# A change to a kernel

A Trainium2 kernel in raw Bass. Each change is traced through the code before it is run; then its result is given, and at the end why.

## The inputs

From the reference program:

~~~python
D_MODEL = 1024
BATCH = 1
SEQ = 512
DEPTH = 1
GRID_W = 64
N_Q_HEADS = 16
N_KV_HEADS = 4
HEAD_DIM = 64
ROPE_THETA = 10000.0
Q_BLOCK = 128
SSD_EXPAND = 2
D_INNER = SSD_EXPAND * D_MODEL
SSD_HEAD_DIM = 64
N_SSD_HEADS = D_INNER // SSD_HEAD_DIM
N_SSD_GROUPS = 4
D_STATE = 128
D_CONV = 5
CHUNK = 128
D_FF = 4 * D_MODEL
EPS = 1e-6
ATTN_Q_DIM = N_Q_HEADS * HEAD_DIM
ATTN_KV_DIM = N_KV_HEADS * HEAD_DIM
CONV_DIM = D_INNER + 2 * N_SSD_GROUPS * D_STATE
D_IN_PROJ = ATTN_Q_DIM + 2 * ATTN_KV_DIM + CONV_DIM + D_INNER + 2 * N_SSD_HEADS + 2 * D_MODEL
DEPTH_2 = 2
N_A = max(1, DEPTH_2 // 2)
N_B = DEPTH_2 - N_A
D_RNN = 1280
RNN_BLOCKS = 10
RNN_BW = D_RNN // RNN_BLOCKS
CONV_WIDTH = 4
LRU_C = 8.0
N_HEADS = 8
QK_NOPE = 128
QK_ROPE = 64
V_DIM = 128
KV_RANK = 256
Q_RANK = 384
ATTN_SCALE = (QK_NOPE + QK_ROPE) ** -0.5
_drawn_inputs = setup_inputs
def setup_inputs(seed=0):
    out = dict(first_inputs(seed))
    for name, value in second_inputs(seed + 1).items():
        if name != "x":
            out[name + "_2"] = value
    return out
def setup_inputs(seed=0):
    import zlib
    import numpy as np
    out = dict(_drawn_inputs(seed))
    spreads = {}
    factors = {'norm1_w': 8.0,
     'norm2_w': 5.822,
     'q_norm_w': 8.0,
     'k_norm_w': 8.0,
     'conv_b': 8.0,
     'ssd_D': 8.0,
     'ssd_norm_w': 8.0,
     'norm_a_2': 4.027,
     'b_rg_2': 8.0,
     'b_ig_2': 8.0,
     'norm_kv_2': 8.0,
     'kv_norm_2': 8.0,
     'norm_b_2': 8.0,
     'q_norm_2': 8.0,
     'final_norm_2': 2.839}
    for name, (base, spread) in spreads.items():
        noise = np.random.default_rng([zlib.crc32(name.encode()), seed]).standard_normal(out[name].shape)
        drawn = base * np.exp(spread * noise) if base else spread * noise
        out[name] = __import__('jax').numpy.asarray(drawn.astype(out[name].dtype))
    for name, factor in factors.items():
        out[name] = (out[name] * factor).astype(out[name].dtype)
    return out
~~~

## The kernel

This version passes the check below. Parts that the changes do not touch are left out, as marked.

~~~python
from contextlib import ExitStack
import concourse.bass as bass
from concourse import mybir
F32 = mybir.dt.float32
F32R = mybir.dt.float32r
BF16 = mybir.dt.bfloat16
ALU = mybir.AluOpType
ACT = mybir.ActivationFunctionType
AX = mybir.AxisListType.X
P = 128
D_MODEL, SEQ = 1024, 512
N_Q, N_KV, HD = 16, 4, 64
D_INNER, N_GROUPS, D_STATE, N_SSD = 2048, 4, 128, 32
D_FF = 4096
D_RNN, RNN_BLOCKS = 1280, 10
N_HEADS, QK_NOPE, QK_ROPE, V_DIM, KV_RANK, Q_RANK = 8, 128, 64, 128, 256, 384
EPS = 1e-6
LRU_C = 8.0
LOG_TERMS = 8
KT = D_MODEL // P
NCH = SEQ // P
PAIRS = D_INNER // P
PPG = PAIRS // N_GROUPS
QT = N_Q * HD // P
Q_RING = 6
KVT = N_KV * HD // P
FQ = D_FF // D_MODEL
RT = D_RNN // P
RNN_LAG = 2
XB = RNN_LAG + 1
# ... lines 31 to 40 stand in the diff
PCOL, _n = {}, 0
for _name, _w in _PRM:
    PCOL[_name] = (_n, _w)
    _n += _w
N_PRM = _n
CONV_TILES = 24
QK = [(kind, t) for t in range(QT) for kind in ("k", "q") if kind == "q" or t < KVT]
QK_AT = {name: j for j, name in enumerate(QK)}
def between(i):
    g, pg = i // PPG, i % PPG
    names = []
    if i + 1 < PAIRS:
        names.append(("xs", i + 1))
    if g + 1 < N_GROUPS and pg >= 2:
        names.append(("B" if pg == 2 else "C", g + 1))
    if g:
        names += [("so", g - 1, m) for m in range(pg * KT // PPG, (pg + 1) * KT // PPG)]
    if i + 1 < PAIRS:
        names.append(("z", i + 1))
    return names
def rnn_steps():
    steps = []
    for n in range(RT + RNN_LAG):
        if n >= RNN_HALF + RNN_LAG:
            steps.append(("gt", n - RNN_HALF - RNN_LAG))
        if n < RT:
            steps.append(("xb", n))
        if n >= RNN_LAG:
            steps.append(("gates", n - RNN_LAG))
    return steps + [("gt", n) for n in range(RT - RNN_HALF, RT)]
RNN_STEPS = rnn_steps()
def plan():
    order, tiles, at = [], {}, 0
    def tile(name, blocks, advance=True):
        nonlocal at
        tiles[name] = (len(tiles), at, blocks)
        if advance:
            at += blocks
            order.append((name, blocks))
    def values_of(g):
        for c in range(NCH):
            tile(("vh", g, c), VHEADS * CKT, advance=(c == NCH - 1))
    tile(("B", 0), KT)
    tile(("C", 0), KT)
    tile(("dt",), KT)
    tile(("xs", 0), KT)
    tile(("z", 0), KT)
    for i in range(PAIRS):
        for name in between(i):
            tile(name, PPG if name[0] == "so" else KT)
    for m in range(KT):
        tile(("so", N_GROUPS - 1, m), PPG)
    for name in QK[:KVT + 1]:
# ... lines 94 to 127 left out
    for h in range(1, N_HEADS):
# ... lines 129 to 131 left out
        if h + 1 < N_HEADS:
# ... lines 133 to 137 left out
    if at % BPS:
        order.append(("pad", BPS - at % BPS))
        at += BPS - at % BPS
    return tiles, order, at // BPS
TILES, ORDER, N_SLABS = plan()
MIXER = ("dt", "B", "C", "xs", "z", "so")
# ... lines 144 to 146 left out
for _name in TILES:
    _ring = (0, 1, 7) if _name[0] in MIXER else (0, 1) if _name[0] in NARROW else \
        (0, 1, 2) if _name[0] in LATENT else (0, 1, 3, 4, 5, 6)
    _b = _ring[_turn % len(_ring)]
    BANK_OF[_name] = (_b, _used[_b])
    _used[_b] += 1
    _turn += 1
CONV = [n for n in TILES if n[0] in ("B", "C", "xs")]
CONV_AT = {n: q for q, n in enumerate(CONV)}
NORMS = ([("n1", KT), ("ssd", PAIRS)] + [(name, 1) for name in QK] + [("n2", KT), ("na", KT), ("nkv", KT), ("ckv", CKT), ("cq", CQT), ("fin", KT)])
NORM_AT, STAT_AT, _n = {}, {}, 0
for _j, (_name, _w) in enumerate(NORMS):
    NORM_AT[_name], STAT_AT[_name] = _j, (_n, _w)
    _n += _w
POOLED = ("ssd", "n2", "na", "nkv", "fin")
POOL_AT, SUM_AT, SQ_USED, _p, _s = {}, {}, [], 0, 0
for _name, _w in NORMS:
    POOL_AT[_name] = _p
    for _k in range(_w):
        if _name in POOLED and _k < _w - 1:
            _p += _k > 0
            SQ_USED.append(("pool", max(_p, POOL_AT[_name] + 1)))
        else:
            _s += 1
            SQ_USED.append(("pe", _s))
    SUM_AT[_name] = _s
ADA_W = 2 * D_MODEL
ADA_G = 3
ADA_RING = 5
SWAP = [i ^ 16 for i in range(32)]
def slab_of(name):
    return TILES[name][1] // BPS
LAST_TILE = {}
for _name in TILES:
    _, _at, _b = TILES[_name]
    for _s in range(_at // BPS, (_at + _b - 1) // BPS + 1):
        LAST_TILE[_s] = TILES[_name][0]
class Steps:
    def __init__(self, eng, sem):
        self.eng, self.sem, self.n = eng, sem, 0
    def __call__(self, ins):
        ins.then_inc(self.sem, 1)
        self.n += 1
    def settle(self):
        self.eng.wait_ge(self.sem, self.n)
def build(nc, d):
    with ExitStack() as ctx:
        stack = [ctx]
        def sb(name, shape, dt=F32):
            return stack[-1].enter_context(nc.sbuf_tensor(name, shape, dt))
        def sem(name):
            return ctx.enter_context(nc.semaphore(name))
        class Arena:
            def __enter__(self):
                stack.append(ExitStack())
# ... lines 202 to 208 stand in the diff
        aH, aL = sb("a_hi", [P, KT, SEQ], F32R), sb("a_lo", [P, KT, SEQ], F32R)
        bH, bL = sb("b_hi", [P, KT, SEQ], F32R), sb("b_lo", [P, KT, SEQ], F32R)
        prm = sb("params", [P, N_PRM])
        cst = sb("consts", [P, 5 * P])
        cstb = sb("consts_bf16", [P, 3 * P], BF16)
        tbc = sb("dt_bias_and_A_log", [P, 4 * N_SSD])
        small = sb("small", [P, 320])
        t = [sb(f"tmp{i}", [P, SEQ]) for i in range(6)]
        sq = [sb(f"sq{i}", [P, SEQ]) for i in range(2)]
        sq_sum = sb("square_sum", [P, SEQ])
        std, rstd, rs_ssd = sb("std", [P, SEQ]), sb("rstd", [P, SEQ]), sb("rstd_ssd", [P, SEQ])
        ident, trif, trib, ones, blk64 = (cst[:, i * P:(i + 1) * P] for i in range(5))
        identb, mask_kq, mask_qk = (cstb[:, i * P:(i + 1) * P] for i in range(3))
        def col(name, i=0, n=1):
            a = PCOL[name][0] + i
            return prm[:, a:a + n]
        modc, gain1, gain2 = small[:, 0:48], small[:, 48:56], small[:, 56:64]
        csl, cth, eps = small[:, 64:72], small[:, 72:80], small[:, 80:81]
        w05, cwh, hbr = small[:, 82:98], small[:, 98:242], small[:, 242:262]
        nsp, lt = small[:, 262:272], small[:, 272:312]
        nsp2 = lt[:, 0:RT]
        mx = [small[:, 312:316], small[:, 316:320]]
        with Arena():
            piece = [sb(f"ada_piece{b}", [P, ADA_W]) for b in range(ADA_RING)]
            acc = sb("ada_acc", [P, ADA_W])
        with Arena():
            csB = sb("cs_rows", [P, 4, SEQ])
            Ex = sb("C_decayed", [P, 4, SEQ])
            Dm = sb("M", [P, 4, SEQ])
            XS = [sb(n, [P, NCH, P]) for n in ("X_state_f", "X_state_b", "X_f", "X_b")]
            BF = [sb(f"B_feat{b}", [P, SEQ]) for b in range(2)]
            CF = [sb(f"C_feat{b}", [P, SEQ]) for b in range(2)]
            BT = sb("B_tok", [P, NCH, P])
            CB = [sb(n, [P, SEQ]) for n in ("CB_f", "CB_b")]
            prev = sb("states", [P, 2, 3, P])
            xsF = [sb(f"x_feat{b}", [P, SEQ]) for b in range(2)]
            R2 = 2 * N_SSD
            dtT, csT, aT, wS, decB, dtw = (sb(n, [P, NCH, R2]) for n in ("dt", "cs", "a", "dt_decay", "chunk_decay",
                                                                          "dt_work"))
            dtx = sb("dt_work2", [P, NCH, R2])
            dtF = Dm[0:R2, 1, :]
            csF = Dm[0:R2, 0, :]
        with Arena():
            rope1 = sb("rope1_table", [P, 2, SEQ])
            kH = [sb(f"k_hi{g}", [HD + 1, SEQ], F32R) for g in range(N_KV)]
            kL = [sb(f"k_lo{g}", [HD + 1, SEQ], F32R) for g in range(N_KV)]
            qH = [sb(f"q_hi{b}", [HD + 1, SEQ], F32R) for b in range(Q_RING)]
            qL = [sb(f"q_lo{b}", [HD + 1, SEQ], F32R) for b in range(Q_RING)]
            vv = sb("v_and_ones", [P, NCH, N_KV, P])
            PT = sb("probs", [P, NCH, SEQ])
            sums = sq_sum
        with Arena():
            cH, cL = sb("c_hi", [P, KT, SEQ], F32R), sb("c_lo", [P, KT, SEQ], F32R)
            piece2 = [sb(f"ada2_piece{b}", [P, ADA_W]) for b in range(2)]
            acc2 = sb("ada2_acc", [P, ADA_W])
        with Arena():
            xacc = [sb(f"xb_conv{b}", [P, SEQ]) for b in range(XB)]
            xH = [sb(f"xb_hi{b}", [P, SEQ], F32R) for b in range(XB)]
            xL = [sb(f"xb_lo{b}", [P, SEQ], F32R) for b in range(XB)]
            t2 = sb("tanh_half_log_a", [P, RT, SEQ])
            xbi = sb("gated_x", [P, RT, SEQ])
            yH = [sb(f"y_hi{b}", [P, SEQ], F32R) for b in range(RT - KT)]
            yL = [sb(f"y_lo{b}", [P, SEQ], F32R) for b in range(RT - KT)]
            root_v = [sb(f"root{b}", [P, SEQ]) for b in range(2)]
            sil = [sb(f"gate_silu{b}", [P, SEQ]) for b in range(2)]
            scan, yF = std, sb("y_full", [P, SEQ])
        with Arena():
            rope2 = rs_ssd
            ckH, ckL = sb("ckv_hi", [P, CKT, SEQ], F32R), sb("ckv_lo", [P, CKT, SEQ], F32R)
            cqH, cqL = sb("cq_hi", [P, CQT, SEQ], F32R), sb("cq_lo", [P, CQT, SEQ], F32R)
            krH, krL = sb("krope_hi", [QK_ROPE + 1, SEQ], F32R), sb("krope_lo", [QK_ROPE + 1, SEQ], F32R)
            qrH = [sb(f"qrope_hi{b}", [QK_ROPE + 1, SEQ], F32R) for b in range(2)]
            qrL = [sb(f"qrope_lo{b}", [QK_ROPE + 1, SEQ], F32R) for b in range(2)]
            knH, knL, qnH, qnL = ([sb(f"{n}{b}", [P, SEQ], F32R) for b in range(2)]
                                  for n in ("knope_hi", "knope_lo", "qnope_hi", "qnope_lo"))
            vm = sb("v_tok", [P, NCH, VHEADS, V_DIM])
            krZ = sb("krope_for_max", [QK_ROPE + 1, SEQ], F32R)
            rstd_kv, gate_x3, den_sum = (sb(n, [P, SEQ]) for n in ("rstd_kv", "gate_third", "prob_sum"))
            G = [t[4], t[5], gate_x3]
            PT2 = sb("probs2", [P, NCH, SEQ])
            ckf = PT2[:, 0:CQT, :]
        bank = [ctx.enter_context(nc.psum_tensor(f"bank{i}", [P, SEQ], F32)) for i in range(8)]
        PST = bank[2]
        XT, STF, STB, YP = bank[3:7]
        M, S, OP, DEN = bank[3:5], bank[5:7], bank[7], bank[4]
        ADA = bank[7]
# ... lines 295 to 301 stand in the diff
        v_step, a_step = sem("vector_step"), sem("scalar_step")
        vec_prep = sem("vector_prep")
        ada_in, ada2_in = ([sem(f"{n}{b}") for b in range(w)] for n, w in (("ada_in", ADA_RING), ("ada2_in", 2)))
        ada_acc, ada_red, mod_ready = sem("ada_added"), sem("ada_reduced"), sem("mod_ready")
        c_th = sem("silu_c")
        sq_ready, stat_mm, std_ready, rstd_ready = sem("square"), sem("square_summed"), sem("std"), sem("rstd")
        sq_added = sem("squares_added")
        nfull = sem("normed")
        hiA, hiB, hiC, hiY, hiK, hiX = (sem(f"hi_{n}") for n in "ABCYKX")
        rdyA, rdyB, rdyC, rdyY, rdyK, rdyX = (sem(f"ready_{n}") for n in "ABCYKX")
        dt_turned = sem("dt_turned")
        sp_x, sp_e = sem("softplus_arg"), sem("softplus_exp")
        a_ready, cs_done, cs_ev, tot_e, cs_sb, cs_dram = (sem(n) for n in ("dt_a", "cs_psum", "cs_tok", "decay_arg",
                                                                           "cs_rows_sb", "cs_rows_dram"))
        wdec, decb = sem("decay_state"), sem("decay_chunk")
        csb_in, e_ready, ed_ready = sem("cs_in"), sem("C_decay"), sem("M_exp")
        conv_th, conv_done, z_th = sem("conv_tanh"), sem("conv_done"), sem("z_tanh")
        xt_done, xs_sc, bt_done, bt_ev, cb_done, cb_ev = (sem(n) for n in ("x_turned", "x_scaled", "B_turned", "B_tok",
                                                                           "CB_psum", "CB_masked"))
        m_ready, ce_ready, st_done, rec_done = sem("M_ready"), sem("CE_ready"), sem("states_psum"), sem("states_run")
        y_done, y_ev, yz_ready = sem("y_psum"), sem("y_out"), sem("y_gated")
        k_ready, q_ready, fills = sem("k_ready"), sem("q_ready"), sem("fills")
        swapped, rot_step, rope_done = sem("halves_swapped"), sem("rotation_product"), sem("roped")
        qk_done, exp_done, pv_done, o_ev = sem("scores"), sem("probs"), sem("pv"), sem("attn_out")
        pair_ready = sem("attn_pair")
        mx_done, mx_red, rows_done, row_ready = sem("max_scores"), sem("max_taken"), sem("max_row"), sem("max_row_in_q")
        mrg = sem("merged")
        lam_e, lam_l = sem("lam_exp"), sem("lam_ln")
        c20, rg_th, ig_th, t2_done, xbi_done, s_done, xbs_done = (sem(n) for n in (
            "conv2_first", "rg_tanh", "ig_tanh", "tanh_half", "gated_x", "sqrt_done", "gated_x_scaled"))
        xb_scaled, gt_scaled = sem("xb_scaled"), sem("gt_scaled")
        p_ready, a_exp, am1_done = sem("decay_variance"), sem("decay"), sem("decay_minus_one")
        g_th, y2_ready = sem("gate_tanh"), sem("y2_ready")
        ck_x = sem("c_normed")
        kr_ready, kn_hi, qr_ready, qn_hi, gh_th = (sem(n) for n in (
            "krope", "kn_hi", "qrope", "qn_hi", "gate2_tanh"))
        qk2, exp2, pv2, o2, mxd2, mxr2, rows2, row2, yb = (sem(n) for n in (
            "scores2", "probs2", "pv2", "attn2_out", "max2_scores", "max2_taken", "max2_row", "max2_row_in_q", "attn2_gated"))
        fin_ready = sem("final_ready")
        lat_scaled, gh_scaled = sem("latent_scaled"), sem("gate2_scaled")
        den_added, den_done = sem("probs_added"), sem("denominator")
        rope2_in = sem("rope2_in")
        def wait_tile(eng, name):
            eng.wait_ge(gemm_done, TILES[name][0] + 1)
        def wait_evac(eng, name):
            b, used = BANK_OF[name]
            eng.wait_ge(evac[b], used + 1)
        def gb(name):
            return bank[BANK_OF[name][0]]
        def inc_evac(ins, name):
            ins.then_inc(evac[BANK_OF[name][0]], 1)
        def inverses(norm):
            j = NORM_AT[norm]
            return j - (j > NORM_AT["ssd"])
        def r32(ap):
            return ap.bitcast(F32)
        block = ctx.enter_context(nc.Block())
        @block.sync
        def _(sp):
            for n, dst in (("prm", prm), ("cst", cst), ("cstb", cstb), ("tb", tbc)):
                src = d[n].partition_broadcast(P) if n == "tb" else d[n]
                sp.dma_start(dst[:, :], src).then_inc(s_in, 16)
            for p in range(KT):
                if p >= ADA_RING:
                    sp.wait_ge(ada_acc, p - ADA_RING + 1)
# ... lines 367 to 383 stand in the diff
            sp.wait_ge(s_out, 16 * KT)
        @block.gpsimd
        def _(pool):
            def fill_attention():
                parts = [(vv[:, :, :, HD:P], 1.0)]
                for g in range(N_KV):
                    parts += [(r32(kH[g][HD:HD + 1, :]), 1.0), (r32(kL[g][HD:HD + 1, :]), 0.0)]
                parts += [(r32(qL[b][HD:HD + 1, :]), 0.0) for b in range(Q_RING)]
                for n, (part, value) in enumerate(parts):
                    nc.gpsimd.memset(part, value).then_inc(fills, 1)
                    pool.wait_ge(fills, n + 1)
            def add_square(norm, k):
                n, step = STAT_AT[norm][0] + k, POOL_AT[norm] + k - 1
                pool.wait_ge(sq_ready, n + 1)
                if k == 1:
                    at = POOLED.index(norm)
                    if at:
                        pool.wait_ge(stat_mm, SUM_AT[POOLED[at - 1]])
                    first = sq[(n - 1) % 2]
                else:
                    pool.wait_ge(sq_added, step)
                    first = sq_sum
# ... lines 406 to 416 stand in the diff
                    pool.wait_ge(den_done, h)
                nc.gpsimd.tensor_tensor(den_sum[:, P:SEQ], PT2[:, 0, P:SEQ], PT2[:, 1, P:SEQ], ALU.add).then_inc(den_added, 1)
                for c in range(2, NCH):
                    pool.wait_ge(exp2, NCH * h + c + 1)
                    pool.wait_ge(den_added, (NCH - 1) * h + c - 1)
                    nc.gpsimd.tensor_tensor(den_sum[:, c * P:SEQ], den_sum[:, c * P:SEQ], PT2[:, c, c * P:SEQ], ALU.add)\
                        .then_inc(den_added, 1)
# ... lines 424 to 430 stand in the diff
                pool.wait_ge(s_rope, 16)
                pool.wait_ge(swapped, j + 1)
                nc.gpsimd.tensor_tensor(t[3][:, :], t[j % 2][:, :], rope1[:, 0, :], ALU.mult).then_inc(rot_step, 1)
                nc.gpsimd.tensor_tensor(t[2][:, :], t[2][:, :], rope1[:, 1, :], ALU.mult).then_inc(rot_step, 1)
                pool.wait_ge(rot_step, 2 * (j + 1))
                nc.gpsimd.tensor_tensor(t[3][:, :], t[3][:, :], t[2][:, :], ALU.add).then_inc(rope_done, 1)
# ... lines 437 to 445 stand in the diff
                for name in turns.get(s, ()):
                    rotate(name)
                for norm, k in squares.get(s, ()):
                    add_square(norm, k)
                for h in heads.get(s, ()):
                    add_probs(h)
                if s == fill_at:
# ... lines 453 to 466 stand in the diff
        def _(act):
            a = Steps(act, a_step)
            A = nc.scalar.activation
            state = {"hi": 0}
# ... lines 471 to 480 stand in the diff
                wait_tile(act, name)
            def square(norm, k, src, scale=1.0):
                n = STAT_AT[norm][0] + k
                if n >= 2:
                    who, steps = SQ_USED[n - 2]
                    act.wait_ge(stat_mm if who == "pe" else sq_added, steps)
                A(sq[n % 2][:, :], src, ACT.Square, scale=scale).then_inc(sq_ready, 1)
            def root(norm, scale, out=std):
                j = NORM_AT[norm]
                act.wait_ge(stat_mm, SUM_AT[norm])
                if j and out is std:
                    act.wait_ge(rstd_ready, inverses(norm))
                A(out[:, :], PST[:, :], ACT.Sqrt, bias=eps, scale=scale).then_inc(std_ready, 1)
            act.wait_ge(s_in, 64)
            act.wait_ge(vec_prep, 1)
            A(cth, col("c", 0, KT), ACT.Tanh, scale=0.5).then_inc(c_th, 1)
            act.wait_ge(s_x, 16)
            for k in range(KT):
                square("n1", k, xF[:, k, :])
            root("n1", 1.0 / D_MODEL)
            hi_upto(AHEAD)
            for k in range(KT):
                act.wait_ge(nfull, k + 1)
                A(aH[:, k, :], t[k % 2][:, :], ACT.Identity, bias=modc[:, k:k + 1]).then_inc(hiA, 1)
            def conv_act(name):
                q = CONV_AT[name]
                tile_in(name)
                wait_evac(act, name)
                if q >= 2:
                    act.wait_ge(conv_done, q - 1)
                A(t[2 + q % 2][:, :], t[q % 2][:, :], ACT.Tanh).then_inc(conv_th, 1)
            def z_act(i):
                tile_in(("z", i))
                if i >= 2:
                    act.wait_ge(yz_ready, i - 1)
                A(zth[i % 2], gb(("z", i))[:, :], ACT.Tanh, scale=0.5).then_inc(z_th, 1)
            conv_act(("B", 0))
            conv_act(("C", 0))
            tile_in(("dt",))
            inc_evac(A(dtF, gb(("dt",))[0:R2, :], ACT.Copy), ("dt",))
            act.wait_ge(sp_x, 1)
            A(dtw[:, :, :], dtw[:, :, :], ACT.Exp).then_inc(sp_e, 1)
            A(tbc[:, R2:2 * R2], tbc[:, R2:2 * R2], ACT.Exp).then_inc(sp_e, 1)
            act.wait_ge(lam_e, 1)
            A(lt[:, RT:2 * RT], lt[:, 0:RT], ACT.Exp).then_inc(lam_l, 1)
            conv_act(("xs", 0))
            z_act(0)
            act.wait_ge(cs_done, 1)
            A(csF, YP[0:R2, :], ACT.Copy).then_inc(cs_sb, 1)
            A(decB[:, :, :], STF[:, 0:NCH * R2], ACT.Exp).then_inc(decb, 1)
            act.wait_ge(cs_sb, 1)
            act.dma_start(d["cs"], csF).then_inc(cs_dram, 16)
# ... lines 533 to 540 left out
            for i in range(PAIRS):
                g = i // PPG
                if i % PPG == 0:
                    act.wait_ge(bt_done, g + 1)
                    A(BT[:, :, :], STB[:, :], ACT.Copy).then_inc(bt_ev, 1)
# ... lines 546 to 549 left out
                if between(i):
                    hi_upto(slab_of(between(i)[0]) + AHEAD)
# ... lines 552 to 563 left out
                for name in between(i):
                    if name[0] == "z":
                        z_act(i + 1)
                    elif name[0] == "so":
                        hi_upto(slab_of(name) + AHEAD)
# ... lines 569 to 571 left out
                A(bH[:, i % KT, :], t_yz[i % 2], ACT.Copy, scale=w05[:, i:i + 1]).then_inc(hiB, 1)
                square("ssd", i, t_yz[i % 2], 0.5)
            hi_upto(slab_of(("so", N_GROUPS - 1, KT - 1)) + AHEAD)
            root("ssd", 1.0 / D_INNER, rs_ssd)
# ... lines 576 to 578 left out
            def qk_copy(name):
# ... lines 580 to 584 left out
                inc_evac(A(t[j % 2][:, :], gb(name)[:, :], ACT.Copy, scale=col(name[0] + "n")), name)
# ... lines 586 to 590 left out
            for c in range(NCH):
                tile_in(("v", c))
                inc_evac(A(vv[:, c, :, 0:HD], gb(("v", c))[:, 0:N_KV * HD].rearrange("p (g d) -> p g d", g=N_KV),
                           ACT.Copy), ("v", c))
            qk_norm(QK[KVT + 1])
            def max_row(h):
                act.wait_ge(rows_done, h + 1)
                A(qH[h % Q_RING][HD:HD + 1, :], M[0][0:1, :], ACT.Copy, scale=-1.0).then_inc(row_ready, 1)
            def round_pair(u):
                act.wait_ge(pair_ready, u + 1)
                if u == 0:
                    wait_tile(act, ("so", N_GROUPS - 1, KT - 1))
                A(bH[:, u, :], t[4 + u % 2][:, :], ACT.Copy).then_inc(hiB, 1)
# ... lines 604 to 629 left out
            for m in range(KT):
# ... lines 631 to 636 left out
                hi_upto(slab_of(("wa", m)) + AHEAD)
                act.wait_ge(mrg, m + 1)
                A(cH[:, m, :], t[4 + m % 2][:, :], ACT.Copy, scale=0.5).then_inc(hiC, 1)
                hi_upto(slab_of(("ga", m + 1) if m + 1 < KT else ("wo", 0)) + AHEAD)
# ... lines 641 to 644 left out
            for m in range(KT):
                hi_upto(slab_of(("wo", m)) + AHEAD)
# ... lines 647 to 652 left out
            for f in range(FQ):
# ... lines 654 to 661 left out
                for m in range(KT):
                    hi_upto(slab_of(("m2", f, m)) + AHEAD)
                    if f == FQ - 1:
                        wait_evac(act, ("m2", f, m))
                        A(aH[:, m, :], xF[:, m, :], ACT.Copy, scale=col("na", m)).then_inc(hiA, 1)
                        square("na", m, xF[:, m, :])
            hi_upto(slab_of(("xb", 0)) + AHEAD)
# ... lines 669 to 676 left out
            def conv_hi(n):
# ... lines 678 to 680 left out
                A(xH[n % XB][:, :], xacc[n % XB][:, :], ACT.Copy).then_inc(hiX, 1)
# ... lines 682 to 710 left out
            def gate_hi(n):
                act.wait_ge(y2_ready, n + 1)
                dst, ev = (bH[:, n, :], hiB) if n < KT else (yH[n - KT][:, :], hiY)
                A(dst, yF[:, :], ACT.Copy, scale=0.5).then_inc(ev, 1)
# ... lines 715 to 729 left out
            for m in range(KT):
                hi_upto(slab_of(("oa", m)) + AHEAD)
                wait_evac(act, ("oa", m))
                A(aH[:, m, :], xF[:, m, :], ACT.Copy, scale=col("nkv", m)).then_inc(hiA, 1)
# ... lines 734 to 737 left out
            hi_upto(slab_of(("ck", 0)) + AHEAD)
            for k in range(KT):
                A(bH[:, k, :], xF[:, k, :], ACT.Copy, scale=col("nb", k)).then_inc(hiB, 1)
            root("nkv", 1.0 / D_MODEL)
            def latent(norm, kind, tiles, n0):
                for i in range(tiles):
                    tile_in((kind, i))
                    act.wait_ge(lat_scaled, n0 + i + 1)
                    square(norm, i, gb((kind, i))[:, :])
                    if norm == "cq" and i < CKT:
                        act.wait_ge(ck_x, i + 1)
                    inc_evac(A(ckf[:, i, :], gb((kind, i))[:, :], ACT.Copy), (kind, i))
            latent("ckv", "ck", CKT, 0)
            hi_upto(slab_of(("cq", 0)) + AHEAD)
            root("ckv", 1.0 / KV_RANK)
            hi_upto(slab_of(("cq", 1)) + AHEAD)
            for i in range(CKT):
                act.wait_ge(ck_x, i + 1)
                A(ckH[:, i, :], t[i % 2][:, :], ACT.Copy).then_inc(hiK, 1)
            latent("cq", "cq", CQT, CKT)
            hi_upto(slab_of(("gh", 0)) + AHEAD)
# ... lines 759 to 765 left out
            def values_in(g):
                for c in range(NCH):
                    name = ("vh", g, c)
                    tile_in(name)
                    inc_evac(A(vm[:, c, :, :], gb(name)[:, :], ACT.Copy), name)
            def key_hi(h):
                tile_in(("kn", h))
                A(knH[h % 2][:, :], gb(("kn", h))[:, :], ACT.Copy).then_inc(kn_hi, 1)
            def query_hi(h):
                tile_in(("qn", h))
                A(qnH[h % 2][:, :], gb(("qn", h))[:, :], ACT.Copy).then_inc(qn_hi, 1)
            def max_row2(h):
                act.wait_ge(rows2, h + 1)
                A(qrH[h % 2][QK_ROPE:QK_ROPE + 1, :], M[0][0:1, :], ACT.Copy, scale=-1.0).then_inc(row2, 1)
            def round_head(h):
                act.wait_ge(yb, h + 1)
                A(aH[:, h, :], t[2][:, :], ACT.Copy, scale=0.5).then_inc(hiA, 1)
            for i in range(CQT):
                act.wait_ge(ck_x, CKT + i + 1)
                A(cqH[:, i, :], t[i % 2][:, :], ACT.Copy).then_inc(hiK, 1)
# ... lines 786 to 789 left out
            hi_upto(slab_of(("qr", 0)) + AHEAD)
            query_hi(0)
            max_row2(0)
            for h in range(N_HEADS):
# ... lines 794 to 801 left out
                if h + 1 < N_HEADS:
                    hi_upto(slab_of(("qn", h + 1)) + AHEAD)
# ... lines 804 to 807 left out
                if h + 2 < N_HEADS:
                    gate_tanh2(h + 2)
                if h + 1 < N_HEADS:
# ... lines 811 to 813 left out
            round_head(N_HEADS - 1)
            for m in range(KT):
                hi_upto(slab_of(("ob", m)) + AHEAD)
# ... lines 817 to 820 left out
        def _(pe):
# ... lines 822 to 828 left out
            def weights(name):
                _, at, blocks = TILES[name]
                for n in range(at, at + blocks):
                    if n == at or n % BPS == 0:
                        pe.wait_ge(lo_done, n // BPS + 1)
                    yield n // BPS % RING, (n % BPS) * P
            def split_mm(out, lh, ll, rh, rl, first, last):
                mm(out, lh, rh, start=first, stop=False)
                mm(out, lh, rl, start=False, stop=False)
                return mm(out, ll, rh, start=False, stop=last)
            def feature_tile(name, hi, lo, ready=None):
                start(name)
                blocks = TILES[name][2]
                for k, (b, o) in enumerate(weights(name)):
                    if ready:
                        pe.wait_ge(*(ready(k) if callable(ready) else (ready[0], ready[1] + k + 1)))
                    ins = split_mm(gb(name)[:, :], whi[b][:, o:o + P], wlo[b][:, o:o + P], hi(k), lo(k), k == 0,
# ... lines 846 to 855 left out
            def stat(norm, k, ones_=None):
                j, (n0, w) = NORM_AT[norm], STAT_AT[norm]
                n = n0 + k
                if norm in POOLED and k < w - 1:
                    return
                pe.wait_ge(sq_ready, n + 1)
                if j and (k == 0 or norm in POOLED):
                    pe.wait_ge(std_ready, j)
                o = ones if ones_ is None else ones_
                if norm in POOLED:
                    pe.wait_ge(sq_added, POOL_AT[norm] + w - 2)
# ... lines 867 to 898 left out
            def mixer_tile(name):
                if name[0] != "so":
# ... lines 901 to 904 left out
            for i in range(PAIRS):
# ... lines 906 to 924 left out
                names = between(i)
                if i + 1 < PAIRS:
                    mixer_tile(names.pop(0))
                if i:
                    stat("ssd", i - 1)
# ... lines 930 to 959 left out
            stat("ssd", PAIRS - 1)
            for m in range(KT):
                mixer_tile(("so", N_GROUPS - 1, m))
# ... lines 963 to 969 left out
            for c in range(NCH):
                start(("v", c))
                for k in range(KT):
                    b, o = blk[KVT * k]
                    ins = split_mm(gb(("v", c))[:, 0:W2], aH[:, k, c * P:(c + 1) * P], aL[:, k, c * P:(c + 1) * P],
                                   whi[b][:, o:o + W2], wlo[b][:, o:o + W2], k == 0, k == KT - 1)
# ... lines 976 to 1078 left out
            def values_tiles(g):
                w4 = VHEADS * V_DIM
                blk = list(weights(("vh", g, 0)))
                for c in range(NCH):
                    start(("vh", g, c))
                    w = slice(c * P, (c + 1) * P)
                    for k in range(CKT):
                        pe.wait_ge(rdyK, k + 1)
                        b, o = blk[VHEADS * k]
                        ins = split_mm(gb(("vh", g, c))[:, :], ckH[:, k, w], ckL[:, k, w],
                                       whi[b][:, o:o + w4], wlo[b][:, o:o + w4], k == 0, k == CKT - 1)
# ... lines 1090 to 1139 left out
            def denominator(h):
                pe.wait_ge(den_added, (NCH - 1) * (h + 1))
                if h + 1 < N_HEADS:
# ... lines 1143 to 1153 left out
            for h in range(N_HEADS):
                scores2(h)
                if h + 1 < N_HEADS:
# ... lines 1157 to 1159 left out
                    if h + 2 < N_HEADS:
# ... lines 1161 to 1165 left out
                for c in range(NCH):
                    values2(h, c)
                    if c == 2 and h + 1 < N_HEADS:
                        row_of_max2(h + 1)
                denominator(h)
                if (h + 1) % VHEADS == 0 and h + 1 < N_HEADS:
# ... lines 1172 to 1178 left out
        def _(ve):
# ... lines 1180 to 1215 left out
            def inverse(norm, out=rstd):
                ve.wait_ge(std_ready, NORM_AT[norm] + 1)
                V.reciprocal(out[:, :], std[:, :]).then_inc(rstd_ready, 1)
                ve.wait_ge(rstd_ready, inverses(norm) + 1)
            def norm_split(n0, gain, hi, lo, hi_sem, hi0, rdy, shift=None):
                def low(k):
                    ve.wait_ge(hi_sem, hi0 + k + 1)
                    if shift is None:
                        ins = V.tensor_tensor(lo[:, k, :], t[k % 2][:, :], r32(hi[:, k, :]), ALU.subtract)
                    else:
                        ins = V.scalar_tensor_tensor(lo[:, k, :], t[k % 2][:, :], shift(k), r32(hi[:, k, :]), ALU.add,
                                                     ALU.subtract)
                    ins.then_inc(rdy, 1)
                for k in range(KT):
                    if k >= 2:
                        low(k - 2)
# ... lines 1232 to 1234 left out
                low(KT - 2)
                low(KT - 1)
                ve.wait_ge(rdy, hi0 + KT)
            def gain_low(norm, k, lo, hi, hi_sem, hi0, rdy):
                ve.wait_ge(hi_sem, hi0 + k + 1)
                V.scalar_tensor_tensor(lo[:, k, :], xF[:, k, :], col(norm, k), r32(hi[:, k, :]), ALU.mult, ALU.subtract)\
# ... lines 1241 to 1314 left out
            v(V.scalar_tensor_tensor(e, col("lam", 0, RT), 0.0, lp, ALU.min, ALU.subtract))
# ... lines 1316 to 1337 left out
            def gated_low(i):
                ve.wait_ge(hiB, i + 1)
                ve.wait_ge(yz_ready, i + 1)
                V.scalar_tensor_tensor(bL[:, i % KT, :], t_yz[i % 2], w05[:, i:i + 1], r32(bH[:, i % KT, :]), ALU.mult,
                                       ALU.subtract).then_inc(rdyB, 1)
            for i in range(PAIRS):
# ... lines 1344 to 1364 left out
                names = between(i)
# ... lines 1366 to 1393 left out
                for name in names:
                    if name[0] == "so":
                        so_evac(name)
                for name in between(i):
# ... lines 1398 to 1408 left out
            for m in range(KT):
                so_evac(("so", N_GROUPS - 1, m))
# ... lines 1411 to 1415 left out
            def split_heads(name, outs, ready, before):
                ve.wait_ge(rope_done, QK_AT[name] + 1)
                for hh, (hi, lo) in enumerate(outs):
# ... lines 1419 to 1423 left out
                    V.tensor_tensor(lo[0:HD, :], t[2][0:HD, :], r32(hi[0:HD, :]), ALU.subtract).then_inc(ready, 1)
# ... lines 1425 to 1440 left out
            def split_pair(u):
                ve.wait_ge(hiB, PAIRS + u + 1)
                V.tensor_tensor(bL[:, u, :], t[4 + u % 2][:, :], r32(bH[:, u, :]), ALU.subtract).then_inc(rdyB, 1)
# ... lines 1444 to 1457 left out
            for h in range(N_Q):
# ... lines 1459 to 1470 left out
                hp, at = slice(h % 2 * HD, (h % 2 + 1) * HD), t[4 + u % 2]
                v(V.tensor_copy(sums[hp, :], OP[HD:P, :]))
                V.tensor_copy(at[hp, :], OP[0:HD, :]).then_inc(o_ev, 1)
# ... lines 1474 to 1477 left out
            for m in range(KT):
# ... lines 1479 to 1494 left out
                V.scalar_tensor_tensor(cL[:, m, :], out[:, :], 0.5, r32(cH[:, m, :]), ALU.mult, ALU.subtract)\
# ... lines 1496 to 1513 left out
            for f in range(FQ):
                for m in range(KT):
# ... lines 1516 to 1521 left out
                    V.tensor_tensor(bL[:, m, :], full[:, :], r32(bH[:, m, :]), ALU.subtract).then_inc(rdyB, 1)
# ... lines 1523 to 1532 left out
            def scale_tile(name, inv, done):
                wait_tile(ve, name)
                V.tensor_tensor(gb(name)[:, :], gb(name)[:, :], inv[:, :], ALU.mult).then_inc(done, 1)
# ... lines 1536 to 1557 left out
            def conv_low(n):
# ... lines 1559 to 1562 left out
                V.tensor_tensor(xL[n % XB][:, :], xacc[n % XB][:, :], r32(xH[n % XB][:, :]), ALU.subtract).then_inc(rdyX, 1)
# ... lines 1564 to 1583 left out
            def y_low(n):
# ... lines 1585 to 1591 left out
                V.scalar_tensor_tensor(lo, yF[:, :], 0.5, r32(hi), ALU.mult, ALU.subtract).then_inc(rdy, 1)
# ... lines 1593 to 1631 left out
            v(V.memset(r32(krH[QK_ROPE:QK_ROPE + 1, :]), 1.0))
            v(V.memset(r32(krL[QK_ROPE:QK_ROPE + 1, :]), 0.0))
            for b in range(2):
                v(V.memset(r32(qrL[b][QK_ROPE:QK_ROPE + 1, :]), 0.0))
                v(V.memset(r32(qrH[b][QK_ROPE:QK_ROPE + 1, :]), 0.0))
            v(V.memset(r32(krZ[QK_ROPE:QK_ROPE + 1, :]), 0.0))
            def compress(norm, gain, n0, tiles, lo):
                def low(i):
                    ve.wait_ge(hiK, n0 + i + 1)
                    hi = (ckH if lo is ckL else cqH)[:, i, :]
                    V.tensor_tensor(lo[:, i, :], t[i % 2][:, :], r32(hi), ALU.subtract).then_inc(rdyK, 1)
                inverse(norm)
                for i in range(tiles):
                    if i >= 2:
                        low(i - 2)
# ... lines 1647 to 1649 left out
                for i in range(max(0, tiles - 2), tiles):
                    low(i)
            def rope(name, hi, lo, ready):
# ... lines 1653 to 1662 left out
                V.tensor_tensor(lo[0:R, :], t[0][0:R, :], r32(hi[0:R, :]), ALU.subtract).then_inc(ready, 1)
# ... lines 1664 to 1678 left out
            def key_low(h):
                b = h % 2
                ve.wait_ge(kn_hi, h + 1)
                inc_evac(V.tensor_tensor(knL[b][:, :], gb(("kn", h))[:, :], r32(knH[b][:, :]), ALU.subtract), ("kn", h))
            def query_low(h):
                b = h % 2
                ve.wait_ge(qn_hi, h + 1)
                inc_evac(V.tensor_tensor(qnL[b][:, :], gb(("qn", h))[:, :], r32(qnH[b][:, :]), ALU.subtract), ("qn", h))
# ... lines 1687 to 1698 left out
            def split_head(h):
                ve.wait_ge(hiA, 4 * KT + h + 1)
                V.scalar_tensor_tensor(aL[:, h, :], t[2][:, :], 0.5, r32(aH[:, h, :]), ALU.mult, ALU.subtract)\
# ... lines 1702 to 1711 left out
            for h in range(N_HEADS):
                if h + 1 < N_HEADS:
# ... lines 1714 to 1718 left out
                if h + 2 < N_HEADS:
                    scale_tile(("gh", h + 2), rstd_kv, gh_scaled)
                if h + 1 < N_HEADS:
                    max2_of(h + 1)
                if h + 2 < N_HEADS:
# ... lines 1724 to 1732 left out
            split_head(N_HEADS - 1)
# ... lines 1734 to 1739 left out
def kernel(x, c, w_ada, b_ada, norm1_w, norm2_w, w_in, q_norm_w, k_norm_w, conv_w, conv_b, A_log, dt_bias, ssd_D,
# ... lines 1741 to 1750 left out
    w_in, w_in_b, w_in_a = arr(w_in)[0], arr(w_in_b_2)[0], arr(w_in_a_2)[0]
# ... lines 1752 to 1760 left out
    o_C = o_B + N_GROUPS * D_STATE
    o_z = o_C + N_GROUPS * D_STATE
# ... lines 1763 to 1769 left out
    def matrix(name):
        kind, i = name[0], name[1] if len(name) > 1 else 0
        return {
            "dt": lambda: np.pad(cols(w_in, o_dt, 0, 2 * N_SSD), ((0, 0), (0, P - 2 * N_SSD))), "B": lambda: cols(w_in, o_B, i),
            "C": lambda: cols(w_in, o_C, i), "xs": lambda: cols(w_in, o_xs, i), "z": lambda: cols(w_in, o_z, i),
            "so": lambda: cols(w_so[PPG * P * i:PPG * P * (i + 1)], 0, name[2]),
            "k": lambda: cols(w_in, o_k, i), "v": lambda: cols(w_in, o_v, 0, N_KV * HD), "q": lambda: cols(w_in, 0, i),
            "ga": lambda: cols(w_in, o_ga, i), "gs": lambda: cols(w_in, o_gs, i), "wa": lambda: cols(w_wa, 0, i),
# ... lines 1778 to 1785 left out
    stream = np.zeros((P, N_SLABS * SLAB), f32)
    at = 0
    for name, blocks in ORDER:
        if name != "pad":
            w = matrix(name)
            stream[:, at:at + blocks * P] = w.reshape(-1, P, w.shape[1]).transpose(1, 0, 2).reshape(P, -1)
        at += blocks * P
    stream = np.ascontiguousarray(stream.reshape(P, N_SLABS, SLAB).transpose(1, 0, 2))
# ... lines 1794 to 1821 left out
    inputs = {
        "prm": prm, "cst": cst, "cstb": cstb, "ws": stream, "rope1": rope1, "rope2": rope2,
# ... lines 1824 to 1836 left out
~~~

## The check

Each version is built for the chip and then run in the instruction-level simulator with its race detector on. The run must end, and the outputs must be finite and agree with the reference within bounds. A version can fail by a data race, a semaphore race, a deadlock, NaN or inf, wrong values, a read of memory that it has not written, or a refusal by the build. The simulator fills memory that was never written with NaN and refuses most reads of bytes that still belong to an earlier tile. The race detector takes semaphore waits and drains, with what follows from them, as order. Queue order serves between TensorE's matmuls and transposes, except in the row-tile case below; on another engine it does not order a compute instruction's write after an earlier compute instruction's read, whatever the distance. It also counts as data races, when nothing orders them, two engines on one PSUM bank and 32-partition quadrant, reads included; two matmuls from different row tiles of one tiling mode into one bank and quadrant; and two Pool instructions in which different Q7 cores both read or both write the same 16 partitions, the cores being counted from each operand's start partition. A wait on an engine's compute instruction covers its earlier compute instructions. Most reads of SBUF or PSUM bytes last written under another tensor's name are refused, padding included.

## Change 1, to the kernel above

~~~diff
--- before.py
+++ after.py
@@ -31,10 +31,11 @@
 RNN_HALF = RT // 2
 CKT, CQT = KV_RANK // P, Q_RANK // P
 VHEADS = 4
-BPS = 8
+BPS = 4
 SLAB = BPS * P
-RING = 3
-AHEAD = 2
+RAW_RING, RING = 4, 7
+POOL_TURN = RAW_RING * RING
+AHEAD = RING - 1
 _PRM = [("norm1", KT), ("norm2", KT), ("qn", 1), ("kn", 1), ("cw", 5 * 24), ("cb", 24), ("ssdD", PAIRS),
         ("ssdn", PAIRS), ("na", KT), ("cw2", 4 * RT), ("cb2", RT), ("brg", RT), ("big", RT), ("lam", RT),
         ("nkv", KT), ("kvn", CKT), ("nb", KT), ("qn2", CQT), ("fin", KT), ("bada", 6 * KT), ("c", KT)]
@@ -202,7 +203,7 @@
                 return self
             def __exit__(self, *e):
                 stack.pop().close()
-        raw = [sb(f"w_raw{b}", [P, SLAB]) for b in range(RING)]
+        raw = [sb(f"w_raw{b}", [P, SLAB]) for b in range(RAW_RING)]
         whi = [sb(f"w_hi{b}", [P, SLAB], F32R) for b in range(RING)]
         wlo = [sb(f"w_lo{b}", [P, SLAB], F32R) for b in range(RING)]
         xF = sb("x_stream", [P, KT, SEQ])
@@ -295,7 +296,7 @@
         zth = [t[4][:, :], t[5][:, :]]
         t_yz = [xsF[0][:, :], xsF[1][:, :]]
         s_in, s_x, s_rope, s_x2, s_out = sem("inputs_in"), sem("x_in"), sem("rope_in"), sem("x_again"), sem("out_done")
-        w_in = [sem(f"slab_in{b}") for b in range(RING)]
+        w_in = [sem(f"slab_in{b}") for b in range(RAW_RING)]
         hi_done, lo_done = sem("slab_hi"), sem("slab_lo")
         gemm_done = sem("tile_done")
         evac = [sem(f"tile_evacuated{b}") for b in range(8)]
@@ -367,17 +368,17 @@
                 sp.dma_start(piece[p % ADA_RING][:, :], d["ada"][p]).then_inc(ada_in[p % ADA_RING], 16)
                 if p == 2:
                     sp.dma_start(xF[:, :, :], d["x"]).then_inc(s_x, 16)
-            for s in range(RING):
+            for s in range(RAW_RING):
                 sp.dma_start(raw[s][:, :], d["ws"][s]).then_inc(w_in[s], 16)
-            whole = N_SLABS // RING * RING
-            with sp.Fori(RING, whole, RING) as s0:
-                for b in range(RING):
-                    sp.wait_ge(lo_done, s0 + (b - RING + 1))
+            whole = N_SLABS // RAW_RING * RAW_RING
+            with sp.Fori(RAW_RING, whole, RAW_RING) as s0:
+                for b in range(RAW_RING):
+                    sp.wait_ge(lo_done, s0 + (b - RAW_RING + 1))
                     sp.dma_start(raw[b][:, :], d["ws"][bass.ds(s0 + b, 1)].rearrange("o p n -> (o p) n"))\
                         .then_inc(w_in[b], 16)
             for s in range(whole, N_SLABS):
-                sp.wait_ge(lo_done, s - RING + 1)
-                sp.dma_start(raw[s % RING][:, :], d["ws"][s]).then_inc(w_in[s % RING], 16)
+                sp.wait_ge(lo_done, s - RAW_RING + 1)
+                sp.dma_start(raw[s % RAW_RING][:, :], d["ws"][s]).then_inc(w_in[s % RAW_RING], 16)
             for m in range(KT):
                 sp.wait_ge(fin_ready, m + 1)
                 sp.dma_start(d["out"][m], xF[:, m, :]).then_inc(s_out, 16)
@@ -406,11 +407,11 @@
                 nc.gpsimd.tensor_tensor(sq_sum[:, :], first[:, :], sq[n % 2][:, :], ALU.add).then_inc(sq_added, 1)
             squares = {}
             for i in range(1, PAIRS - 1):
-                squares.setdefault(slab_of((between(i + 1) or [("so", N_GROUPS - 1, 0)])[0]) + 2, []).append(("ssd", i))
+                squares.setdefault(slab_of((between(i + 1) or [("so", N_GROUPS - 1, 0)])[0]) + 4, []).append(("ssd", i))
             for norm, kind in (("n2", "wo"), ("na", "m2"), ("nkv", "oa"), ("fin", "ob")):
                 for m in range(1, KT - 1):
                     tile = (kind, FQ - 1, m) if kind == "m2" else (kind, m)
-                    squares.setdefault(min((TILES[tile][1] + TILES[tile][2] - 1) // BPS + 3, N_SLABS), []).append((norm, m))
+                    squares.setdefault(min((TILES[tile][1] + TILES[tile][2] - 1) // BPS + RING, N_SLABS), []).append((norm, m))
             def add_probs(h):
                 pool.wait_ge(exp2, NCH * h + 2)
                 if h:
@@ -424,7 +425,7 @@
             heads = {}
             for h in range(N_HEADS):
                 last = ("gh", h + 2) if h + 2 < N_HEADS else ("qn", min(h + 1, N_HEADS - 1))
-                at = (TILES[last][1] + TILES[last][2] - 1) // BPS + 1
+                at = (TILES[last][1] + TILES[last][2] - 1) // BPS + (1 if h + 2 < N_HEADS else RAW_RING)
                 heads.setdefault(min(at, N_SLABS), []).append(h)
             def rotate(name):
                 j = QK_AT[name]
@@ -437,9 +438,11 @@
             turns = {}
             for name in QK:
                 turns.setdefault(slab_of(name) + RING + (QK_AT[name] <= KVT), []).append(name)
-            def low(b, done):
+            def low(n, done):
+                b = n % RING
                 pool.wait_ge(hi_done, done)
-                nc.gpsimd.tensor_tensor(wlo[b][:, :], raw[b][:, :], r32(whi[b][:, :]), ALU.subtract).then_inc(lo_done, 1)
+                nc.gpsimd.tensor_tensor(wlo[b][:, :], raw[n % RAW_RING][:, :], r32(whi[b][:, :]), ALU.subtract)\
+                    .then_inc(lo_done, 1)
             fill_at = slab_of(("so", N_GROUPS - 1, KT - 1))
             stops = sorted({0, fill_at, *turns, *squares, *heads, N_SLABS} - {n for n in (*turns, *squares) if n > N_SLABS})
             for s, end in zip(stops, stops[1:]):
@@ -453,14 +456,14 @@
                     pool.wait_ge(lo_done, s)
                     pool.wait_ge(rdyB, PAIRS)
                     fill_attention()
-                turns_of_ring = (end - s) // RING
+                turns_of_ring = (end - s) // POOL_TURN
                 if turns_of_ring > 1:
-                    with pool.Fori(s, s + turns_of_ring * RING, RING) as s0:
-                        for j in range(RING):
-                            low((s + j) % RING, s0 + (j + 1))
-                    s += turns_of_ring * RING
+                    with pool.Fori(s, s + turns_of_ring * POOL_TURN, POOL_TURN) as s0:
+                        for j in range(POOL_TURN):
+                            low(s + j, s0 + (j + 1))
+                    s += turns_of_ring * POOL_TURN
                 for n in range(s, end):
-                    low(n % RING, n + 1)
+                    low(n, n + 1)
             for norm, k in squares.get(N_SLABS, ()):
                 add_square(norm, k)
         @block.scalar
@@ -471,10 +474,10 @@
             def hi_upto(s):
                 while state["hi"] <= min(s, N_SLABS - 1):
                     n = state["hi"]
-                    act.wait_ge(w_in[n % RING], 16 * (n // RING + 1))
+                    act.wait_ge(w_in[n % RAW_RING], 16 * (n // RAW_RING + 1))
                     if n >= RING:
                         act.wait_ge(gemm_done, LAST_TILE.get(n - RING, 0) + 1)
-                    A(whi[n % RING][:, :], raw[n % RING][:, :], ACT.Copy).then_inc(hi_done, 1)
+                    A(whi[n % RING][:, :], raw[n % RAW_RING][:, :], ACT.Copy).then_inc(hi_done, 1)
                     state["hi"] += 1
             def tile_in(name):
                 hi_upto(slab_of(name) + AHEAD)
~~~

### Trace

1. Hunks, in order.
 - Constants: BPS 8→4, so SLAB is 512. RAW_RING=4, RING=7, POOL_TURN=28, AHEAD=6.
 - `raw` has RAW_RING buffers. `whi` and `wlo` keep RING.
 - `w_in` has four semaphores.
 - Sync: loads run on the ring of 4 against `lo_done`.
 - Pool stops: `ssd` squares at +4, other squares at +RING, `heads` at +1 or +RAW_RING. `turns` changes through RING.
 - `low(n, done)` takes `b = n % RING` and `raw[n % RAW_RING]`. The Pool loop steps by 28.
 - Scalar: `hi_upto` uses both rings.

2. Space. Before: 9 buffers × 1024 × 4 B = 36,864 B per partition. After: (4+7+7) × 512 × 4 B = 36,864 B. Growth is zero. One semaphore is added to a list below the 256 on the core, of which some are reserved.

3. Is `raw` reuse ordered? Slab 4 goes to raw[0] after `lo_done` ≥ 4+0-3 = 1, which is low(0) finished. low(0) waited for `hi_done` ≥ 1, so the Scalar read is over too. Slab 7 (b=3) waits for 4. In the tail, `s - RAW_RING + 1` is the same expression. Scalar waits for `16 * (n // 4 + 1)`: slab 4 asks 32 on w_in[0], and only one load per semaphore is in flight. The full multiple of 16 is awaited, as the Trainium skill's DMA page requires. Ordered.

4. Is `whi`/`wlo` reuse ordered? hi(7) writes whi[0] after `gemm_done` reaches LAST_TILE[0]+1. low(7) writes wlo[0] after `hi_done` ≥ 8, so after those matmuls. `weights` yields `n // BPS % RING` and waits for `lo_done` at each slab boundary. Both ring indices match the producer.

5. Pool loop. `low(s + j, s0 + (j + 1))` with step 28 = 4×7 keeps both (s+j)%7 and (s+j)%4 right on every trip. With s=5, second trip s0=33, j=0: b=5, raw 1, and 33%7=5, 33%4=1. Short runs fall to the unrolled `low(n, n + 1)`.

6. Does an operand run over the shorter slab? `vh` reads `o:o + w4`, w4=512, now a whole slab, so o must be 0. Under BPS=8, starts a and a+4 both had to fit in 8 blocks, which already forces a%4=0. Every such tile then starts on a 4-block slab. `v` takes 256 columns from an even block, which also fits. Closed by arithmetic on the passing layout.

7. Start. `hi_upto(AHEAD)` makes hi 0..6 with no `gemm_done` wait. hi(6) needs slab 6, hence `lo_done` ≥ 3, and Pool has no early stop. It proceeds. A tile of v (16 blocks) spans 4 slabs, below 7.

8. Can the Pool stops deadlock? Stuck at stop X, Pool has `lo_done` = X, so Scalar can reach hi(X+3).
 - ssd i, S = slab of between(i+1)[0], stop S+4, reach S+7. Before `square("ssd", i)` Scalar needs at most z at S-2, +6 = S+4. To get Pool to the stop, hi(S+3) is needed, which that same call issues. Safe both ways.
 - wo m, slabs W, W+1: stop W+8. Square m is preceded by hi_upto(W+6); square m+2, which needs the Pool sum m, is preceded by hi_upto(W+8). Safe.
 - oa m has 10 blocks: its last slab L gives stop L+7, and oa m+1 starts at L or L+1, so hi reaches at least L+6. Safe.
 - fin: stops W0+10, +12, +14, the rest capped at N_SLABS and run after the loop. Safe.

9. Rotation. A q tile at slab Q rotates at Q+7; `tile_in` issues hi(Q+6). If Pool is stuck there, reach is Q+10 and two later q tiles ask only Q+10. For k0, q0, k1 at K, K+2, K+4 the stops are K+8, K+10, K+12, equal in blocks to the old ones if these tiles are contiguous. v at K+6 asks hi(K+12), requiring `lo_done` K+9, past the rotation of k0 only. q1 asks hi(K+16), needing K+13, past all three; `qk_norm(QK[KVT + 1])` stands after the v loop. The bodies that fix the norm order of k1 are left out.

10. Heads. For h=7 the stop is the end E of qn 7, +4, so reach is E+7. Before head 7's exponentials Scalar asks slab_of(qn 7)+6 ≤ E+6, so the new RAW_RING term is what lets it through. With +1 reach would be E+4. Head 6's sum needs hi(E+3), issued in its own iteration at the latest. E+4 is below N_SLABS because 16 slabs of `ob` follow, so no entry of `heads` lands on the last, unexecuted stop.

11. For h<6 the stop is one past gh(h+2). If gh starts at slab g and ends at g+1, reach is g+5 while `gate_tanh2(h + 2)`, if it calls tile_in, asks g+6. Is this a hang? It makes Scalar depend on `add_probs(h)`, which needs `exp2` of head h and the previous denominator. It stops only if some of head h's exponentials stand after the gate call. The exponential lines are left out; a position before it among the hidden lines 794–807 is consistent with the prior order, so no cycle is shown.

12. Finer waits on `so`. Where i + 1 < PAIRS, z_act in the same loop waits for both through its own tile anyway. The final call waits for so(3,6), previously so(3,5); the extra bank needed is the one freed by so(3,3), where so(3,2) was needed before, with the same `so_evac`.

13. Does the fill overwrite `xsF` early? `fill_attention` waits for `rdyB` 16, which does not cover Scalar's `square("ssd", 15, ...)` reading xsF[1]. Pool has also run low(fill_at-1), waiting for hi(fill_at-1). With so(2,6) at S, fill_at = S+9; iteration 15 issues hi at most to S+7, so hi(S+8) comes from the hi_upto after that square. A wait on an engine's compute instruction covers its earlier compute instructions, so the square is ordered, by a margin of one slab.

14. Weighing. Rings, counts and space agree. The riskiest new access is the fill over the last squared tile, closed by `pool.wait_ge(hi_done, done)` for slab S+8. What remains open is a hang around the heads or k1, which rests on hidden order and is not shown. The forecast is a pass.

Verdict before the run: it passes the check (chance of passing: 80 in 100).

### Result

The version passed the check. It also gave the right result on a Trainium2 chip.

## Why change 1 passed

A near version deadlocked:

~~~text
DeadlockException: Deadlock detected!
simulate(): machine quiescent with 8 timeline(s) still parked — deadlock:
  Core 0: PL waits for ACT, ACT waits for SP, SP waits for PL.
  The program has branches, so an instruction said to be still to come may never run.
  Core 0: PL is stuck at I-1171 (EventSemaphore, just before kernel.py:419): probs2 (Sem221) is 28 and must be >= 30. ACT I-4447 (Activation, kernel.py:803) would add 1, but comes 9 instructions after I-4431, where ACT is stuck; 3 more instructions would add to it.
[cut]
~~~

From that version to this one:

~~~diff
--- before.py
+++ after.py
@@ -426,5 +426,5 @@
             for h in range(N_HEADS):
                 last = ("gh", h + 2) if h + 2 < N_HEADS else ("qn", min(h + 1, N_HEADS - 1))
-                at = (TILES[last][1] + TILES[last][2] - 1) // BPS + 1
+                at = (TILES[last][1] + TILES[last][2] - 1) // BPS + (1 if h + 2 < N_HEADS else RAW_RING)
                 heads.setdefault(min(at, N_SLABS), []).append(h)
             def rotate(name):
~~~

The place most likely to break is the stop where Pool adds the last head's probabilities. `at` for heads 6 and 7 comes from `("qn", 7)`; let E be its last slab. Stopped there, Pool has made `lo_done` equal `at`, and sync may load slab n only once `lo_done` reaches `n - RAW_RING + 1`, so Scalar can convert up to `at` + 3. Before head 7's exponentials Scalar calls `hi_upto(slab_of(("qn", h + 1)) + AHEAD)`. That tile has three blocks (`CQT`), so the call asks for E+5 or E+6.

With `+ 1` the reach is E+4, short of both. With `RAW_RING` the stop is E+4 and the reach E+7, which suffices.

The near version's message fits: `probs2` is 28 and must be 30, which is `NCH * h + 2` for h = 7. Pool waits for Scalar, Scalar for sync (likely a `w_in` wait inside `hi_upto`), and sync for Pool's `lo_done`. The only differing line is `at`.

Before the change, `+ 1` was safe because raw ring and look-ahead matched: the reach was E+3 against at most E+2. The deciding rule comes from the code; the message confirms the cycle.

The trace in hindsight. Step 10 decided it: reach E+7, a request of at most E+6, and E+4 with the old term all recount correctly.

Step 8 has one wrong number: "is preceded by hi_upto(W+8)". If square m follows the W+6 call, square m+2 follows the call for slab W+4, which asks W+10. This still lies within the reach of W+11.

Steps 9, 11 and 13 rested partly on left-out lines or layout. The pass settles their open doubts about k1, about heads 0 to 5 and about the fill in the simulator. The near run, where head 7 is the one stuck, also got past heads 0 to 5. Step 14 named the fill as riskiest; the near run points to step 10's stop.

To carry over. When a load ring becomes shorter than the converted ring and look-ahead grows, recompute for every stop of the freeing engine how far loads can run, and compare it with the furthest slab requested before the awaited work.
